# A change to a kernel

A Trainium2 kernel in Tile. Each change is traced through the code before it is run; then its result is given, and at the end why.

## The inputs

From the reference program:

~~~python
D_MODEL = 1024
BATCH = 1
SEQ = 512
DEPTH = 1
DEC_BATCH = 8
DEC_SEQ = 1
PAST_LEN = 1024
PAGE_SIZE = 128
N_HEADS = 8
HEAD_DIM = 64
KV_HEADS = 2
GQA_GROUP = N_HEADS // KV_HEADS
D_ATTN = N_HEADS * HEAD_DIM
D_CONV = D_MODEL - D_ATTN
D_KV = KV_HEADS * HEAD_DIM
CMP_BLOCK = 32
CMP_STRIDE = 16
CMP_RATIO = CMP_BLOCK // CMP_STRIDE
CMP_HIDDEN = HEAD_DIM
SLC_BLOCK = 64
SLC_TOPN = 16
N_LOCAL_BLOCKS = 2
WINDOW = 512
FORCED_SCORE = 1e4
CONV_WIDTH = 31
N_EXPERT_GROUPS = 4
EXPERTS_PER_GROUP = 8
N_EXPERTS = N_EXPERT_GROUPS * EXPERTS_PER_GROUP
D_EXPERT = 256
MOE_TOPK = 2
Q_BLOCK = 128
EPS = 1e-6
NEG_INF = -1e30
D_IN = D_ATTN + 6 * D_KV + 3 * N_HEADS + 2 * D_CONV
kernel_name = 'hymba_nsa_conformer_hmoe_step'
~~~

## The kernel

This version passes the check below. Parts that the changes do not touch are left out, as marked.

~~~python
from contextlib import ExitStack
import ml_dtypes
import numpy as np
import concourse.bass as bass
import concourse.tile as tile
from concourse import mybir
F32 = mybir.dt.float32
BF16 = mybir.dt.bfloat16
F32R = mybir.dt.float32r
I32 = mybir.dt.int32
AF = mybir.ActivationFunctionType
ALU = mybir.AluOpType
AX = mybir.AxisListType
# ... lines 14 to 17 left out
SEQ, D, NB, DH, NE, DE = 512, 1024, 8, 64, 32, 256
NT = SEQ + NB
CAP = 64
NF = 6
# ... lines 22 to 34 left out
WOC, WOI, FI = 2, 2, (0, 0, 0, 0)
QUEUE = "wsC sq C wsA gw new r0 r1 r2 r3"
FILL, FILLC = 3, 4
PRE = (7, 2, 5)
HV = 4
OV0 = NE + HV
MAXX = 16
NBLK = OV0 + MAXX
BIG = 8192.0
# ... lines 44 to 46 left out
UP = 5
# ... lines 48 to 81 left out
def _route():
    p = np.arange(128)
    e32 = np.arange(32)[None, :]
    su, al = np.zeros((128, 34)), np.zeros((128, 34))
# ... lines 86 to 102 left out
_RC, _ROFF = _route()
def layout(x):
# ... lines 105 to 121 left out
    col = lambda v: v.reshape(4, 128).T
# ... lines 123 to 160 left out
def body(tc, I, O, dbg=lambda *a: None):
    nc = tc.nc
    es = ExitStack()
    def pool(name, bufs=1, **kw):
        return es.enter_context(tc.tile_pool(name=name, bufs=bufs, **kw))
    V, S, G, PE, SP = nc.vector, nc.scalar, nc.gpsimd, nc.tensor, nc.sync
    cp = pool("cp")
# ... lines 168 to 174 left out
    def small(name, n=256):
        return e2.tile([128, 264], F32, tag="a1", bufs=6, name=name)[:, :n]
    def mid(name, n=512):
        return e2.tile([128, 512], F32, tag="b2", bufs=4, name=name)[:, :n]
    def acc(name, shape=(128, 512)):
        return ps.tile(list(shape), F32, tag="A", bufs=4, name=name)
    def tps(name, shape=(128, 512)):
        return ps.tile(list(shape), F32, tag="T", bufs=2, name=name)
    def lng(name, shape=(128, 512)):
        return ps.tile(list(shape), F32, tag="O", bufs=2, name=name)
    turn = [0]
    mark = {}
    def evac(out, in_, scale=None, eng=None):
        if eng is None:
            eng = "VS"[turn[0] % 2]
            turn[0] += 1
        if eng == "S":
            mark["S"] = S.activation(out, in_, AF.Copy, scale=1.0 if scale is None else scale)
        elif scale is None:
            mark["V"] = V.tensor_copy(out, in_)
        else:
            mark["V"] = V.tensor_scalar(out, in_, scale, None, op0=ALU.mult)
    def carve(t):
        at = [0]
# ... lines 199 to 207 left out
    CI = cp.tile([128, _EARLY], F32, name="CI")
# ... lines 209 to 212 left out
    w2 = pke[:, 32:96]
# ... lines 214 to 219 left out
    def K(name):
        if name in _ROFF:
            a, n, half_ = _ROFF[name]
            return RC[:, a:a + n].bitcast(BF16) if half_ else RC[:, a:a + n]
        a, n = _OFF[name]
        return (CI if name == "pio" else CA)[:, a:a + n]
    ident, sel = CI[:, 0:128], CI[:, 128:256]
# ... lines 227 to 230 left out
    def load_raw(kind, pr, hs=(0, 1)):
# ... lines 232 to 285 left out
    def rsq(out, in_, scale, eps, n, m=128):
# ... lines 287 to 296 left out
    class Comp:
# ... lines 298 to 300 left out
        def flip(self, h, sp, R):
            n, b = self.n, self.base(h)
            if sp == 0:
                self.T[h] = (page("cTs") if n == 128 else mid("cTp")).rearrange("p (c s k n) -> p c s k n", c=2, s=4, k=2)
            for c in range(2):
                p = tps("cT", (128, 4, n))
                for j in range(4):
                    s8, k = 2 * sp + j // 2, j % 2
                    PE.transpose(p[:, j, :], R[b:b + n, c, k, 2 * s8:2 * s8 + 2, :], ident[b:b + n, b:b + n])
                evac(self.T[h][:, c, 2 * sp:2 * sp + 2].rearrange("p s k n -> p (s k) n"), p, eng=None if n == 128 else "S")
# ... lines 311 to 318 left out
        def close(self):
            n, pr, hid = self.n, self.pr, self.hid
            nx = small("nx", 2 * n).rearrange("p (k n) -> p k n", k=2)
            S.activation(nx, pr[1], AF.Copy)
            pre = small("pre", 2 * n).rearrange("p (k n) -> p k n", k=2)
            V.scalar_tensor_tensor(pre[:, :, 0:n - 1], pr[0][:, :, 0:n - 1], pbias, nx[:, :, 1:n], op0=ALU.add, op1=ALU.add)
            S.activation(nx[:, :, 0:n - 1], pre[:, :, 0:n - 1], AF.Tanh, scale=0.5)
            V.scalar_tensor_tensor(hid[:, :, 0:n - 1], nx[:, :, 0:n - 1], 1.0, pre[:, :, 0:n - 1], op0=ALU.add, op1=ALU.mult)
    def reorder(pr, h):
        R = page("cR").rearrange("p (c k s d) -> p c k s d", c=2, k=2, s=8)
# ... lines 329 to 352 left out
        S.activation(th4, c4, AF.Tanh, scale=0.5)
        cs4 = small("cs4")
        V.scalar_tensor_tensor(cs4, th4, 1.0, c4, op0=ALU.add, op1=ALU.mult)
# ... lines 356 to 398 left out
    for j in range(len(units) + 2):
        if j < len(units):
            pr, h, sp = units[j]
            ahead_to(EN + 1 + int(EV * j))
            if sp == 0:
                R = reorder(pr, h)
            comps[pr].flip(h, sp, R)
        if j == 1:
            pb = tps("pb", (128, 1))
# ... lines 408 to 442 left out
        V.tensor_tensor(lo, full, hi, op=ALU.subtract)
    def input_tile(i):
        for hh in range(2):
            p = tps("xT")
# ... lines 447 to 450 left out
            for j in range(4):
                c = 4 * hh + j
                o, s_ = full[:, 128 * j:128 * j + 128], p[:, 128 * j:128 * j + 128]
# ... lines 454 to 461 left out
        S.activation(jk, x, AF.Square, accum_out=st[:, 0:1])
# ... lines 463 to 472 left out
        V.tensor_scalar(wdwh, wdw, 0.5, None, op0=ALU.mult)
# ... lines 474 to 497 left out
    def conv(blk):
# ... lines 499 to 502 left out
        for k in range(29, -1, -1):
            s_ = 30 - k
# ... lines 505 to 519 left out
        V.tensor_tensor(sT_, sT_, wk.unsqueeze(2).to_broadcast([128, 4, 8, 30]), op=ALU.mult)
        V.tensor_reduce(ys, sT_, axis=AX.X, op=ALU.add)
# ... lines 522 to 528 left out
        for blk in range(4):
# ... lines 530 to 542 left out
        PE.matmul(p, sq, one, start=True, stop=True)
# ... lines 544 to 591 left out
        for blk in range(4):
# ... lines 593 to 666 left out
    V.tensor_scalar(gate, gate, 0.5, 0.5, op0=ALU.mult, op1=ALU.add)
# ... lines 668 to 683 left out
    for blk in range(4):
# ... lines 685 to 687 left out
    for g in range(4):
# ... lines 689 to 694 left out
        for h, (a, b) in enumerate(halves):
            evac(qT[:, g, a:b], pq[h][:, :260], 0.125, "S")
        catch_up(AL[2 + g])
        if g == AG:
            plus_one_times(4, g2q)
            mrow = dr.tile([4, 1024], F32, name="mrow")
            for r in range(4):
                SP.dma_start(mrow.rearrange("i (c r j) -> r i c j", r=4, j=32)[r:r + 1],
# ... lines 703 to 707 left out
        if g == CN:
            with tc.issue_after(op.ins):
                centre()
                for h in range(2):
                    cpr.flip(h, 0, rawp)
                    cpr.flip(h, 1, rawp)
    for pr in range(4):
        t = page(f"win{pr}")
        SP.dma_start(t, I["WIN"][pr])
# ... lines 717 to 719 left out
    for k in range(2):
        o = qb[64 * k:64 * k + 64, :, 0:16].rearrange("p r (b k g) -> p r b k g", b=2, k=2)[:, :, :, k, :]
        V.tensor_copy(o, qT[64 * k:64 * k + 64, :, 512:520].rearrange("p g (r b) -> p r b g", b=2))
    knT, Pc, imT, msl, Pn = dec(128), dec(128), dec(128), dec(128), dec(128)
# ... lines 724 to 730 stand in the diff
    def softmax(P, gcol):
        st = e2.tile([128, 4], F32, name="sst", tag="sst", bufs=4)
        V.tensor_reduce(st[:, 0:1], P, axis=AX.X, op=ALU.max, negate=True)
        S.activation(P, P, AF.Exp, bias=st[:, 0:1], accum_out=st[:, 1:2])
        V.reciprocal(st[:, 2:3], st[:, 1:2])
        if gcol is None:
# ... lines 737 to 739 left out
    def compressed():
        psc = acc("psc", (128, 128))
        for pr in range(4):
            PE.matmul(psc[32 * pr:32 * pr + 32, :], qb[:, pr, :], kcT[:, pr, :], start=True, stop=True)
        V.tensor_tensor(Pc, psc, K("mcmp"), op=ALU.add)
        rc_ = softmax(Pc, None)
        V.tensor_scalar(Pc, Pc, rc_, None, op0=ALU.mult)
    def block_scores():
        pim = tps("pim", (128, 128))
        PE.matmul(pim, Pc, K("gg"), start=True, stop=True)
        evac(imT, pim)
    def selection():
        pim2 = tps("pim2", (128, 17))
        PE.matmul(pim2, imT, K("ov"), start=True, stop=True)
# ... lines 754 to 756 left out
        V.tensor_reduce(sc[:, 0:1], cand[:, 0], axis=AX.X, op=ALU.min)
        V.scalar_tensor_tensor(cand[:, 1], cand[:, 0], sc[:, 0:1], K("io14"), op0=ALU.is_equal, op1=ALU.mult)
# ... lines 759 to 764 left out
    def gates_new():
        pkn = tps("pkn", (128, 128))
        PE.transpose(pkn, kvs[:, 0:128], ident)
        evac(knT, pkn)
        pgt = tps("pgt", (128, 24))
        PE.matmul(pgt, K("eg"), kgs, start=True, stop=True)
        ghm = e2.tile([128, 3, 8], F32, name="ghm", bufs=1)
        V.tensor_tensor(ghm, pgt.rearrange("p (r h) -> p r h", r=3), K("hm").unsqueeze(1).to_broadcast([128, 3, 8]), op=ALU.mult)
        V.tensor_reduce(gs, ghm, axis=AX.X, op=ALU.add)
        V.tensor_scalar(gs, gs, 0.5, 0.5, op0=ALU.mult, op1=ALU.add)
    def scores_new():
        psn = acc("psn", (128, 64))
        for pr in range(4):
            PE.matmul(psn[32 * pr:32 * pr + 32, :], qb[:, pr, :], knT[:, 32:96], start=True, stop=True)
        evac(sn, psn, None, "S")
        V.memset(Pn, 0.0)
    def mix_compressed():
        V.tensor_scalar(Pc, Pc, gs[:, 0:1], None, op0=ALU.mult)
        pcT = tps("pcT", (128, 128))
        PE.transpose(pcT, Pc, ident)
        PcT = mid("PcT", 128)
        evac(PcT, pcT)
        for pr in range(4):
            PE.matmul(po[32 * pr:32 * pr + 32, :], PcT[:, 32 * pr:32 * pr + 32], Vc[:, pr, :], start=True, stop=False)
    def chunks(h):
        for sp in range(2):
            cpr.add(h, sp)
        if h:
            cpr.close()
    def router_weights():
# ... lines 795 to 800 stand in the diff
            PE.matmul(pbw, B2T[:, 32 * c + 8:32 * c + 9].to_broadcast([128, 128]), wrg[:, c, :], start=(c == 0), stop=(c == 7))
        V.tensor_tensor(bw, pbw, b36, op=ALU.add)
    def compressed_prompt():
        V.memset(kcbd, 0.0)
        pk = acc("pkp", (128, 32))
        for k in range(2):
            PE.matmul(pk[64 * k:64 * k + 64, :], w2[0:64], hidp[0:64, k, :], start=True, stop=True)
        for k in range(2):
            V.tensor_scalar(kcbd[64 * k:64 * k + 64, 32 * k:32 * k + 32], pk[64 * k:64 * k + 64, :], 0.5, None, op0=ALU.mult)
        pvv = acc("pvp", (32, 128))
        for k in range(2):
            PE.matmul(pvv[:, 64 * k:64 * k + 64], hidp[64:128, k, :], w2[64:128], start=True, stop=True)
        evac(Vcp, pvv, 0.5, "S")
    def keys_turned(br):
        p = tps("kTp")
        for i in range(4):
            PE.transpose(p[:, 128 * i:128 * i + 128], kv12[:, br, i, 0:128], ident)
        evac(KF[:, br], p)
# ... lines 819 to 821 left out
    def scores(kind, n, mask, noff):
        P = page("Ps", 2056) if kind == "SLC" else Pwin
        todo = []
        def close():
            sb, pr, kT, pS = todo.pop(0)
            PE.matmul(pS[32 * pr:32 * pr + 32, :], qb[:, pr, :], kT, start=True, stop=True)
            if pr == 3:
                V.tensor_tensor(P[:, 512 * sb:512 * sb + 512].rearrange("p (s c) -> p s c", s=4), pS.rearrange("p (s c) -> p s c", s=4),
                                mask.unsqueeze(1).to_broadcast([128, 4, 128]), op=ALU.add)
# ... lines 831 to 864 left out
    T = dict(spread=spread, im=block_scores, sel=selection, gn=gates_new, sn=scores_new, mc=mix_compressed, c0=lambda: chunks(0),
# ... lines 866 to 891 left out
    for pr in range(4):
        PE.matmul(po[32 * pr:32 * pr + 32, :], PnT[:, 32 * pr:32 * pr + 32], kvs[:, 128:256], start=False, stop=True)
    nw = O[8][0].rearrange("b (n s) c k d -> b n s (c k d)", s=8)
    for pr in range(4):
# ... lines 896 to 910 left out
    V.tensor_tensor(oTs[:, :, 0:8], oTr[:, :, 0:8], gat.unsqueeze(2).to_broadcast([128, 4, 8]), op=ALU.mult)
    dbg("oTr", oTr)
    wo = {}
    def load_wo(*js):
        for j in js:
            t = page(f"wo{j}")
            SP.dma_start(t, I["WO"][j])
            wo[j] = t.rearrange("p (g n) -> p g n", g=4)
    ahead = {j: [] for j in range(NF)}
    def fetch(n):
        for j in range(NF):
            while n and len(ahead[j]) < 3:
                nm, b = ("WG", "WU", "WD")[len(ahead[j])], NE - NF + j
                t = page(f"{nm}{j}")
                SP.dma_start(t, I[nm][128 * b:128 * b + 128])
                ahead[j].append(t)
                n -= 1
    idb = cp.tile([128, 128], BF16, name="idb")
    cmb = cp.tile([128, 128], BF16, name="cmb")
    with tc.issue_after(mark["V"].ins):
        V.tensor_copy(idb, ident)
        V.tensor_copy(cmb, K("cm"))
    oTp = qT
    half = lambda t, j: t[:, 1024 * j:1024 * j + 1024]
    hrow = dr.tile([NT, 1024], F32, name="hrow")
    xrow = dr.tile([SEQ, 1024], F32, name="xrow")
# ... lines 937 to 942 stand in the diff
        V.memset(zs, 0.0)
        V.tensor_copy(zs[:, :, 0:8], zc[:, :, 512:520])
    def out_new(j):
        pq = acc(("wsA", "wsC")[j], (128, 256))
# ... lines 947 to 954 left out
        evac(pqs[:, j], pq)
        yield
    def conv_out():
        for n in range(2):
            for i in range(4):
                p = lng("woC")
# ... lines 961 to 964 left out
                cx, xh = mid("cx"), x1[i][:, 512 * n:512 * n + 512]
                S.activation(cx, p, AF.Copy, scale=ra[:, 1, i:i + 1])
                G.tensor_tensor(cx, cx, m2b[:, 512 * n:512 * n + 512], op=ALU.mult)
                G.tensor_tensor(xh, xh, cx, op=ALU.add)
# ... lines 969 to 974 left out
    for br in range(2):
        for k, (r, r_) in enumerate(ends):
            S.activation(KS[r, k, br], KF[r, br], AF.Copy)
            S.activation(KS[r_, k, br], KF[r, br], AF.Copy)
        for k, (r, r_) in enumerate(ends):
            V.tensor_tensor(KL[r, br], KF[r, br], KS[r, k, br], op=ALU.subtract)
    def split_q(i):
        t = slice(128 * i, 128 * i + 128)
        for k, (r, r_) in enumerate(ends):
            S.activation(QS[k][r, :, t], qT[r, :, t], AF.Copy)
            V.tensor_tensor(QS[k][r_, :, t], qT[r, :, t], QS[k][r, :, t], op=ALU.subtract)
    ss2 = cp.tile([128, 8], F32, name="ss2")
    rs2 = cp.tile([128, 8], F32, name="rs2")
# ... lines 988 to 990 left out
    def box(*d, half_=False):
        n = int(np.prod(d))
        t = take((n + 1) // 2).bitcast(BF16)[:, :n] if half_ else take(n)
        nm = "abcd"[:len(d)]
        return t.rearrange(f"p ({' '.join(nm)}) -> p {' '.join(nm)}", **dict(zip(nm, d))) if len(d) > 1 else t
    lg = box(5, 36)
    le, eq, eb = (e2.tile([128, 2, 32], F32, name=nm, bufs=1) for nm in ("le", "eq", "eb"))
    OH = box(5, 2, 32, half_=True)
    Cb = box(5, 32, half_=True)
    rk = box(3, 10)
    t8 = box(2, 8)
    sel3 = box(10, 3)
    kk = box(10)
# ... lines 1004 to 1009 stand in the diff
    def route_start():
        G.memset(onb, 1.0)
        V.memset(lg[:, 4], 0.0)
    order = [4, 0, 1, 2, 3]
    def first(out, x, n, m, s_):
        V.tensor_reduce(m, x, axis=AX.X, op=ALU.max)
        t = eq[:, 0, :n]
        V.scalar_tensor_tensor(t, x, m, K("rev")[:, :n], op0=ALU.is_equal, op1=ALU.mult)
        V.tensor_reduce(s_, t, axis=AX.X, op=ALU.max)
        if out is not None:
            V.tensor_scalar(out, t, s_, None, op0=ALU.is_equal)
    def choose(i):
        if i == 4:
            V.tensor_tensor(lg[:32, 4], plg[4][:32], b36[:32], op=ALU.add)
        else:
            V.tensor_tensor(lg[:, i], plg[i], lg[:, i], op=ALU.add)
            V.scalar_tensor_tensor(lg[:, i], lg[:, i], rs2[:, i:i + 1], bw, op0=ALU.mult, op1=ALU.add)
        v = lambda k: sm[:, k, i:i + 1]
        first(None, lg[:, i, 0:4], 4, v(0), v(7))
        ng = eb[:, 0, 0:4]
        V.tensor_scalar(ng, eq[:, 0, :4], v(7), NEG, op0=ALU.not_equal, op1=ALU.mult)
        x, x2 = le[:, 0], le[:, 1]
        V.tensor_tensor(x.rearrange("p (g e) -> p g e", g=4), lg[:, i, 4:36].rearrange("p (g e) -> p g e", g=4),
                        ng.unsqueeze(2).to_broadcast([128, 4, 8]), op=ALU.add)
        first(OH[:, i, 0], x, 32, v(1), v(7))
        V.scalar_tensor_tensor(x2, OH[:, i, 0], 3 * NEG, x, op0=ALU.mult, op1=ALU.add)
        first(OH[:, i, 1], x2, 32, v(2), v(7))
# ... lines 1037 to 1052 stand in the diff
        for j in range(2):
            V.tensor_scalar(Rs[:, i, j], K("slot"), r_[:, j:j + 1], None, op0=ALU.is_equal)
        s3 = sel3[:, 2 * i:2 * i + 2]
        V.tensor_scalar(s3[:, :, 0], k, 0.0, None, op0=ALU.is_equal)
        V.tensor_scalar(s3[:, :, 1], k, 1.0, None, op0=ALU.is_equal)
# ... lines 1058 to 1066 stand in the diff
        V.tensor_tensor(x1s, x1s, m4[:, 2], op=ALU.mult)
        V.tensor_tensor(x1s, x1s, xs4, op=ALU.add)
        dbg("x1s", x1s)
        quarter_rstd(rs2[:, 4:5], x1s, 1.0 / D, EPS)
# ... lines 1071 to 1079 stand in the diff
        for c in range(8):
            PE.matmul(ql_[:32, :], h2sT[:, 32 * c:32 * c + 32], wrg[:, c, :], start=(c == 0), stop=(c == 7))
        V.tensor_tensor(wA, wrg, A2T.unsqueeze(2).to_broadcast([128, 8, 36]), op=ALU.mult)
        yield
        route_start()
        choose(4)
        yield
        place(4)
        yield
    def project(i, n):
        pA = lng("woA")
        for g in range(4):
            PE.matmul(pA, oTp[:, g, 128 * i:128 * i + 128], wo[2 * n][:, g], start=(g == 0), stop=(g == 3))
# ... lines 1093 to 1098 stand in the diff
        p = tps("h2T")
        for j in range(4):
            PE.transpose(p[:, 128 * j:128 * j + 128], xh[:, 128 * j:128 * j + 128], ident)
        xT = mid("x1T")
        evac(xT, p, eng="S")
        yield
        plg[i] = tps("plg", (128, 36))
        for c in range(4):
            PE.matmul(plg[i], xT[:, 128 * c:128 * c + 128], wA[:, 4 * n + c, :], start=(c == 0), stop=(c == 3))
        if n == 0:
            S.activation(lg[:, i], plg[i], AF.Copy)
    def rows(i):
        for n in range(2):
            yield from project(i, n)
            yield
# ... lines 1114 to 1126 stand in the diff
        S.activation(sqs, oTr.unsqueeze(2).to_broadcast([128, 4, 4, 32]), AF.Square)
        f = fold(sqs.rearrange("p g r b -> p g (r b)"), G)
        yield
        row_stats(0, 4, f)
        yield
    def gate_wo():
        for n in range(2):
            G.tensor_tensor(wo[2 * n], wo[2 * n], m2b[:, 512 * n:512 * n + 512].unsqueeze(1).to_broadcast([128, 4, 512]), op=ALU.mult)
# ... lines 1135 to 1144 left out
                yield True
    fills = queue()
    def fill(n=None):
        if n is None:
            n = FILL
# ... lines 1150 to 1156 stand in the diff
        if i < 3:
            split_q(i + 1)
        if i == WOC:
            load_wo(1, 3)
            w1_, w2_ = page("mA"), page("mB")
            (m2b, A2b), (B2b, pqs) = [(half(t, 0), half(t, 1)) for t in (w1_, w2_)]
            h2b = [m2b, pqs]
            pqs = pqs[:, 0:512].rearrange("p (j f) -> p j f", j=2)
            SP.dma_start(m2b, mrow[0:1, :].to_broadcast([128, 1024]))
            x1p = [page("x1a"), page("x1b")]
            x1 = [half(x1p[i // 2], i % 2) for i in range(4)]
            for a in range(4):
                SP.dma_start(x1[a], I["X"][a])
# ... lines 1170 to 1177 stand in the diff
        if br == 1:
            tile_start(i)
        L = 128 * (i + 1)
        nh = (4, 2, 1, 1)[i]
        P = [page("P").rearrange("p (g t) -> p g t", g=4) for _ in range(2)]
        st = [e2.tile([128, 3, 4], F32, name="ast", tag="ast", bufs=6) for _ in range(2)]
        for h0 in range(0, 4, nh):
            pS = [acc("pSp"), acc("pSp")]
            q_, heads = slice(128 * i, 128 * i + 128), [(g, (g - h0) * L) for g in range(h0, h0 + nh)]
            both = [(k, slice(64 * k, 64 * k + 64)) for k in range(2)]
# ... lines 1188 to 1199 left out
            for k in range(2):
                V.tensor_reduce(st[k][:, 0, h0:h0 + nh], pS[k][:, :nh * L].rearrange("p (h l) -> p h l", h=nh),
                                axis=AX.X, op=ALU.max, negate=True)
# ... lines 1203 to 1254 left out
    def part_c(i, Pc):
# ... lines 1256 to 1260 left out
        for k in range(2):
            pT = tps("pTc", (32, 4, 128))
            for g in range(4):
                PE.transpose(pT[:, g, :], Pc[:, k, g, :], ident)
            PT = mid("PTc")
            evac(PT[:32].rearrange("p (g t) -> p g t", g=4), pT)
# ... lines 1267 to 1270 left out
        V.tensor_tensor(oTp[:, :, 128 * i:128 * i + 128], oTv, gat.unsqueeze(2).to_broadcast([128, 4, 128]), op=ALU.mult)
        later.append(lambda i=i, f=fold(sq, G, small("sqf", 128)): row_stats(0, i, f))
# ... lines 1273 to 1285 left out
    fetch(PRE[0])
    fill()
    later.pop()()
    ready.add(3)
# ... lines 1290 to 1410 stand in the diff
        SP.dma_start(m5h[64 * h:64 * h + 64], mrow[3:4, 512 * h:512 * h + 512].to_broadcast([64, 512]))
    def at(W):
        g, u, d = W
        return g.rearrange("p (c f) -> p c f", c=8), u.rearrange("p (c f) -> p c f", c=8), d.rearrange("p (c n) -> p c n", c=2)
    def weights(j):
        if j < NF:
            return at(ahead[j])
        e = nc.values_load(exi[0:1, j - NF:j - NF + 1], engines=[mybir.EngineType.SP], min_val=0, max_val=NE - 1,
                           skip_runtime_bounds_check_because="the positions are a permutation of the experts")
        W = [page(f"eg{j}"), page(f"eu{j}"), page(f"ed{j}")]
        for t, nm in zip(W, ("WG", "WU", "WD")):
            SP.dma_start(t, I[nm][bass.ds(e * 128, 128)])
        return at(W)
    def left(x):
        W = spare[x % len(spare)]
        for t, nm in zip(W, ("WG", "WU", "WD")):
            G.indirect_dma_start(out=t, out_offset=None, in_=I[nm],
                                 in_offset=bass.IndirectOffsetOnAxis(ap=xix[:, x:x + 1], axis=0), bounds_check=NE * 128 - 1, oob_is_err=False)
        return at(W)
# ... lines 1430 to 1436 stand in the diff
        xT = xTs[pr % 2].rearrange("p (c t) -> p c t", c=8)
        p = tps("xTp")
        with in_turn():
# ... lines 1440 to 1446 stand in the diff
        if b not in pgus:
            pgus[b] = acc("pgu", (128, 256))
        with in_turn():
            for c, (h, w) in ((c, hw) for c in cs for hw in enumerate(W[:2])):
                chain[0] = PE.matmul(pgus[b][64 * h:64 * h + 64, :], xT[:, c, 64 * s_:64 * s_ + 64], w[:, c, :], start=(c == 0), stop=(c == 7))
    def hidden(b):
# ... lines 1453 to 1459 stand in the diff
        with in_turn():
            for c in range(2):
                chain[0] = PE.transpose(pT[:, c, :], hd[64:128, 128 * c:128 * c + 128], ident[64:128, 64:128])
        hTs_[b] = small("hTe", 128).rearrange("p (c t) -> p c t", c=2)
        evac(hTs_[b], pT, eng="V")
    def down(b, wd):
        hT_ = hTs_.pop(b)
        pd = acc("pd")
        with in_turn():
            for c, h in ((0, 0), (0, 1), (1, 0), (1, 1)):
                chain[0] = PE.matmul(pd[64 * h:64 * h + 64, :], hT_[:, c, :], wd[:, c, 512 * h:512 * h + 512], start=(c == 0), stop=(c == 1))
        ot = mid("ot")
        V.tensor_scalar(mt, m5h, fl[:, 0, b:b + 1], fl[:, 1, b:b + 1], op0=ALU.mult, op1=ALU.add)
        V.scalar_tensor_tensor(ot, pd, wtb[:, b:b + 1], mt, op0=ALU.mult, op1=ALU.mult)
        st = G.indirect_dma_start(out=yrow[:, :], out_offset=bass.IndirectOffsetOnAxis(ap=six[:, b:b + 1], axis=0), in_=ot, in_offset=None,
                                  bounds_check=4 * NT - 1, oob_is_err=False)
        for o in scat:
            tc.declare_no_dep(st.ins, o.ins, reason="rows of other slots")
        scat.append(st)
    def in_turn():
        return tc.issue_after(chain[0].ins) if chain[0] is not None else ExitStack()
    def run(blocks, asks):
# ... lines 1482 to 1497 stand in the diff
                turned(b // 2 + 1, 1)
            before = b, W[2]
# ... lines 1500 to 1509 stand in the diff
        for _ in range(2 if NF <= j < NF + HV else 1):
            todo.append((len(todo), lambda j=j, hold=hold: hold.setdefault(0, hold.get(0) or weights(j))))
    run(todo, asked)
    gfq = cp.tile([128, 256], F32, name="gfq", tag="c1")
    with tc.issue_after(mark["S"].ins):
        S.dma_start(gfq, I["GFQ"])
    gfb = page("gf")[:, 0:1024]
    SP.dma_start(gfb, I["GF"])
    xt = [page("xt0"), page("xt1")]
    for i in range(4):
        SP.dma_start(half(xt[i // 2], i % 2), xrow[128 * i:128 * i + 128])
    spare = [[page(f"sg{j}"), page(f"su{j}"), page(f"sd{j}")] for j in range(3)]
    nxv = nc.values_load(nxi[0:1, 0:1])
    with tc.If(nxv > 0):
        chain[0] = None
        gather(OV0 // 2)
        run([(b, lambda b=b: left(b - OV0)) for b in range(OV0, NBLK)], asked)
# ... lines 1527 to 1532 left out
    for i in range(4):
        for j in range(2):
            SP.dma_start(half(yt[i], j), ry[128 * i:128 * i + 128, 1024 * j:1024 * j + 1024])
# ... lines 1536 to 1542 left out
        (G if i in GT else V).tensor_tensor(x, x, t, op=ALU.add)
# ... lines 1544 to 1568 left out
        G.tensor_tensor(fs, fs, m5s, op=ALU.mult)
        G.tensor_tensor(fs, fs, x1s, op=ALU.add)
    op = None
    for nm in ORD.split():
        with tc.issue_after(op.ins) if op is not None and nm[0] in ISS else ExitStack():
# ... lines 1574 to 1584 left out
def kernel(**inputs):
# ... lines 1586 to 1588 left out
    arrays, ins, outs = {}, {}, []
    for name, a in layout(inputs).items():
        arrays[f"in_{name}"] = a
        ins[name] = nc.dram_tensor(f"in_{name}", a.shape, mybir.dt.from_np(a.dtype), kind="ExternalInput").ap()
    for i, shape in enumerate(_OUTS):
        outs.append(nc.dram_tensor(f"out_{i}", shape, F32, kind="ExternalOutput").ap())
# ... lines 1595 to 1598 left out
~~~

## The check

Each version is built for the chip and then run in the instruction-level simulator with its race detector on. The run must end, and the outputs must be finite and agree with the reference within bounds. A version can fail by a data race, a semaphore race, a deadlock, NaN or inf, wrong values, a read of memory that it has not written, or a refusal by the build. The simulator fills memory that was never written with NaN and refuses most reads of bytes that still belong to an earlier tile. Tile gives a tile its slot at its first write; tiles of one tag take their slots in the order in which the code first writes them, while other ready work may be reordered; a deadlock over slots is found when the kernel is built.

## Change 1, to the kernel above

~~~diff
--- before.py
+++ after.py
@@ -724,7 +724,7 @@
     gs = cp.tile([128, 3], F32, name="gs")
     sn = e2.tile([128, 64], F32, name="sn", bufs=1)
     po = lng("po", (128, 128))
-    A2T, B2T = cp.tile([128, 8], F32, name="A2T"), small("B2T")
+    A2T, B2c, B2T = cp.tile([128, 8], F32, name="A2T"), cp.tile([128, 8], F32, name="B2c"), small("B2T")
     bw = cp.tile([128, 36], F32, name="bw")
     kcbd = cp.tile([128, 64], F32, name="kcbd")
     Vcp = cp.tile([32, 128], F32, name="Vcp")
@@ -795,6 +795,7 @@
         t = small("A2t")
         V.transpose(t, m4[:, 4])
         V.transpose(B2T, m4[:, 3])
+        V.tensor_copy(B2c, B2T.rearrange("p (c b) -> p c b", c=8)[:, :, 8])
         V.tensor_copy(A2T, t.rearrange("p (c b) -> p c b", c=8)[:, :, 8])
         pbw = acc("pbw", (128, 36))
         for c in range(8):
@@ -937,6 +938,7 @@
     yrow = dr.tile([4 * NT, 512], F32, name="yrow")
     m5s = cp.tile([128, 256], F32, name="m5s")
     x1s = cp.tile([128, 256], F32, name="x1s", tag="c2")
+    b2q = cp.tile([128, 256], F32, name="b2q")
     zs = e2.tile([128, 4, 32], F32, name="zs", bufs=1)
     with tc.issue_after(mark["V"].ins):
         V.tensor_copy(m5s, m4[:, 5])
@@ -1004,6 +1006,8 @@
     sm = box(8, 5)
     Rs = box(5, 2, 128, half_=True)
     BO = box(3, 10, NBLK, half_=True)
+    BS = box(2, 10, NF, half_=True)
+    gix = cp.tile([128, NBLK // 2], I32, name="gix")
     OH3 = BO.rearrange("p f a b -> p (f a b)")[:, :960].rearrange("p (a b c) -> p a b c", a=10, b=3)
     onb = cp.tile([128, 128], BF16, name="onb")
     plg, pps = {}, {}
@@ -1037,16 +1041,20 @@
         if i == 4:
             V.tensor_scalar(OH[:, 4], OH[:, 4], K("valid"), None, op0=ALU.mult)
         V.tensor_tensor(Cb[:, i], OH[:, i, 0], OH[:, i, 1], op=ALU.add)
+        if i == 3:
+            static_part(i)
         pps[i] = tps("pps", (128, 32))
         before = order[:order.index(i)]
         for n, a in enumerate(before):
             PE.matmul(pps[i], onb, Cb[:, a, :], start=(n == 0), stop=False)
         PE.matmul(pps[i], K("trl"), Cb[:, i, :], start=(not before), stop=True)
+    def rank(i):
+        V.tensor_tensor(eb, OH[:, i], pps[i].unsqueeze(1).to_broadcast([128, 2, 32]), op=ALU.mult)
+        V.tensor_reduce(rk[:, 0, 2 * i:2 * i + 2], eb, axis=AX.X, op=ALU.add)
     def place(i):
-        m = eb
-        V.tensor_tensor(m, OH[:, i], pps[i].unsqueeze(1).to_broadcast([128, 2, 32]), op=ALU.mult)
         r, k, r_ = rk[:, 0, 2 * i:2 * i + 2], kk[:, 2 * i:2 * i + 2], rk[:, 1, 2 * i:2 * i + 2]
-        V.tensor_reduce(r, m, axis=AX.X, op=ALU.add)
+        if i != 3:
+            rank(i)
         V.tensor_tensor(t8, r.unsqueeze(2).to_broadcast([128, 2, 8]), K("thr").unsqueeze(1).to_broadcast([128, 2, 8]), op=ALU.is_ge)
         V.tensor_reduce(k, t8, axis=AX.X, op=ALU.add)
         V.scalar_tensor_tensor(r_, k, -64.0, r, op0=ALU.mult, op1=ALU.add)
@@ -1058,9 +1066,31 @@
         V.tensor_scalar(s3[:, :, 2], k, 2.0, -1.0, op0=ALU.is_ge, op1=ALU.mult)
         V.tensor_tensor(OH3[:, 2 * i:2 * i + 2], OH[:, i].unsqueeze(2).to_broadcast([128, 2, 3, 32]),
                         s3.unsqueeze(3).to_broadcast([128, 2, 3, 32]), op=ALU.mult)
+        if i != 3:
+            static_part(i)
         V.scalar_tensor_tensor(k, k, -1.0, s3[:, :, 2], op0=ALU.mult, op1=ALU.mult)
         if i == 4:
             V.tensor_scalar(k, k, K("inv"), None, op0=ALU.add)
+    def static_rows():
+        RsF = small("RsF").bitcast(BF16).rearrange("p (j s) -> p j s", j=4)
+        rank(3)
+        for j in range(2):
+            V.tensor_scalar(RsF[:, j], K("slot"), rk[:, 0, 6 + j:7 + j], None, op0=ALU.is_equal)
+        pf = acc("pf", (128, NF))
+        for n, i in enumerate(order):
+            for j in range(2):
+                for f in range(2):
+                    chain[0] = PE.matmul(pf, RsF[:, j] if i == 3 else Rs[:, i, j], BS[:, f, 2 * i + j],
+                                         start=(n + j + f == 0), stop=(n == 4 and j + f == 2))
+        gf = pf.rearrange("p (a s) -> p a s", s=2)
+        for s_ in range(2):
+            op = V.tensor_scalar(gix[64 * s_:64 * s_ + 64, 0:NF // 2], gf[64 * s_:64 * s_ + 64, :, s_], BIG, None, op0=ALU.add)
+        return op
+    def static_part(i):
+        P_ = slice(NE - NF, NE)
+        o = OH[:, i, :, P_] if i == 3 else OH3[:, 2 * i:2 * i + 2, 0, P_]
+        V.tensor_scalar(BS[:, 0, 2 * i:2 * i + 2], o, K("pio"), None, op0=ALU.mult)
+        V.tensor_scalar(BS[:, 1, 2 * i:2 * i + 2], o, 128.0 * i - BIG, None, op0=ALU.mult)
     def new_rows():
         V.tensor_scalar(pqs[:, 0], pqs[:, 0], ra[:, 0, 4:5], None, op0=ALU.mult)
         V.scalar_tensor_tensor(x1s, pqs[:, 1], ra[:, 1, 4:5], pqs[:, 0], op0=ALU.mult, op1=ALU.add)
@@ -1071,9 +1101,11 @@
         h2s = small("h2s")
         V.scalar_tensor_tensor(h2s, x1s, rs2[:, 4:5], m4[:, 4], op0=ALU.mult, op1=ALU.mult)
         V.tensor_tensor(h2s, h2s, m4[:, 3], op=ALU.add)
+        h2r = small("h2r")
+        V.tensor_tensor(h2r, h2s, b2q, op=ALU.subtract)
         for q in range(4):
             S.dma_start(hrow[512:520, :].rearrange("b (c r j) -> b c r j", r=4, j=32)[:, :, q],
-                        h2s[32 * q:32 * q + 8].rearrange("p (c j) -> p c j", c=8))
+                        h2r[32 * q:32 * q + 8].rearrange("p (c j) -> p c j", c=8))
         h2sT = small("h2sT")
         V.transpose(h2sT, h2s)
         ql_ = plg[4] = tps("plg", (128, 36))
@@ -1093,6 +1125,7 @@
             yield
         xh = x1[i][:, 512 * n:512 * n + 512]
         V.scalar_tensor_tensor(xh, pA, ra[:, 0, i:i + 1], xh, op0=ALU.mult, op1=ALU.add)
+        (V if i + n == 4 else G).tensor_tensor(h2b[i % 2][:, 512 * n:512 * n + 512], xh, A2b[:, 512 * n:512 * n + 512], op=ALU.mult)
         SP.dma_start(xrow[128 * i:128 * i + 128, 512 * n:512 * n + 512], xh)
         S.activation(mid("sqx"), xh, AF.Square, scale=1.0 / 32, accum_out=ss2[:, 2 * i + n:2 * i + n + 1])
         yield
@@ -1114,13 +1147,12 @@
         V.scalar_tensor_tensor(rs2[:, i:i + 1], ss2[:, 2 * i:2 * i + 1], EPS, ss2[:, 2 * i + 1:2 * i + 2], op0=ALU.add, op1=ALU.add)
         G.tensor_tensor(rs2[:, i:i + 1], rs2[:, i:i + 1], mh[:, 0:1], op=ALU.pow)
         h2 = h2b[i % 2]
-        hop = S.activation(h2, x1[i], AF.Copy, scale=rs2[:, i:i + 1])
-        G.tensor_tensor(h2, h2, A2b, op=ALU.mult)
-        G.tensor_tensor(h2, h2, B2b, op=ALU.add)
+        S.activation(h2, h2, AF.Copy, scale=rs2[:, i:i + 1])
         SP.dma_start(hrow[128 * i:128 * i + 128, :], h2)
         choose(i)
         yield
-        place(i)
+        if i < 3:
+            place(i)
         yield
     def stats_new():
         sqs = mid("sqs").rearrange("p (g r b) -> p g r b", g=4, r=4)
@@ -1150,7 +1182,7 @@
         for _ in range(n):
             if not next(fills, False):
                 break
-    later = []
+    later, chain = [], [None]
     m2b = A2b = B2b = h2b = pqs = x1 = None
     def tile_start(i):
         nonlocal m2b, A2b, B2b, h2b, pqs, x1
@@ -1170,8 +1202,11 @@
             ready.add("C")
         if i == WOI:
             load_wo(0, 2)
-            for v, r in ((A2b, 4), (B2b, 3)):
-                SP.dma_start(v, mrow[r - 2:r - 1, :].to_broadcast([128, 1024]))
+            SP.dma_start(A2b, mrow[2:3, :].to_broadcast([128, 1024]))
+            G.memset(B2b, 0.0)
+            for q in range(4):
+                SP.dma_start(b2q[32 * q:32 * q + 8].rearrange("p (c j) -> p c j", c=8),
+                             mrow[1:2, :].rearrange("o (c r j) -> o c r j", r=4, j=32)[:, :, q].to_broadcast([8, 8, 32]))
             ready.add("A")
         fetch(FI[i])
     def part_a(i, br):
@@ -1290,121 +1325,7 @@
     dbg("oTp", oTp[:, :, 0:512])
     fetch(PRE[1])
     fill(1000)
-    fetch(PRE[2])
-    pct = tps("pct", (32, 1))
-    pcb = acc("pcb", (128, 32))
-    for n, i in enumerate(order):
-        PE.matmul(pct, Cb[:, i, :], onb[:, 0:1], start=(n == 0), stop=(n == 4))
-    for n, i in enumerate(order):
-        PE.matmul(pcb, onb, Cb[:, i, :], start=(n == 0), stop=(n == 4))
-    hl = cp.tile([32, 12], BF16, name="hl")
-    V.scalar_tensor_tensor(hl[:, 0:1], pct, 64.0, K("dmask")[:32], op0=ALU.is_gt, op1=ALU.mult)
-    V.tensor_tensor(hl[:, 1:2], K("dmask")[:32], hl[:, 0:1], op=ALU.subtract)
-    V.tensor_scalar(hl[:, 4:12], K("thr")[:32], pct, None, op0=ALU.is_lt)
-    with nc.allow_low_precision(reason="a whole number up to 8"):
-        V.tensor_reduce(hl[:, 2:3], hl[:, 4:12], axis=AX.X, op=ALU.add)
-    px = acc("px", (128, 3, 33))
-    col = lambda k: hl[:, k:k + 1].to_broadcast([32, 128])
-    PE.matmul(px[:, 0, :], col(0), K("su")[:32, :33], start=True, stop=True)
-    PE.matmul(px[:, 1, :], col(1), K("su")[:32, :33], start=True, stop=False)
-    PE.matmul(px[:, 1, :], col(0), K("al")[:32, :33], start=False, stop=True)
-    PE.matmul(px[:, 2, :], col(2), K("su")[:32, :33], start=True, stop=True)
-    T = cp.tile([128, 3, 32], BF16, name="T")
-    hB = cp.tile([128, 32], F32, name="hB")
-    q = cp.tile([128, 4, 33], F32, name="q")
-    D_, P_ = slice(0, NE - NF), slice(NE - NF, NE)
-    with tc.issue_after(mark["V"].ins):
-        V.tensor_copy(T[:, 0, P_], K("eio")[:, :NF])
-    V.memset(hB, 0.0)
-    V.tensor_scalar(hB[:, D_], pcb[:, D_], 64.0, None, op0=ALU.is_gt)
-    V.tensor_copy(q[:, 0:3], px)
-    rh, ql, nx = q[:, 0], q[:, 1], q[:, 2]
-    w = q[:, 3, :32]
-    V.tensor_tensor(w, rh[:, :32], ql[:, :32], op=ALU.subtract)
-    V.tensor_tensor(w, w, hB, op=ALU.mult)
-    V.tensor_tensor(w, w, ql[:, :32], op=ALU.add)
-    pos = cp.tile([128, 32], F32, name="pos")
-    with tc.issue_after(mark["V"].ins):
-        V.tensor_copy(pos[:, P_], K("eio")[:, :NF])
-    V.tensor_scalar(pos[:, D_], w[:, D_], float(NF), None, op0=ALU.add)
-    V.scalar_tensor_tensor(T[:, 0, D_], w[:, D_], float(HV), pos[:, D_], op0=ALU.min, op1=ALU.add)
-    V.scalar_tensor_tensor(hB, rh[:, :32], float(HV), hB, op0=ALU.is_lt, op1=ALU.mult)
-    ov = cp.tile([128, 33], F32, name="ov")
-    V.scalar_tensor_tensor(ov, rh, float(HV), nx, op0=ALU.min, op1=ALU.subtract)
-    V.scalar_tensor_tensor(w, T[:, 0], 1.0 - OV0, ov[:, :32], op0=ALU.add, op1=ALU.add)
-    V.tensor_tensor(w, w, hB, op=ALU.mult)
-    V.scalar_tensor_tensor(T[:, 1], w, float(OV0), ov[:, :32], op0=ALU.add, op1=ALU.subtract)
-    V.scalar_tensor_tensor(T[:, 2], ov[:, :32], 1.0 - OV0, hB, op0=ALU.add, op1=ALU.add)
-    V.tensor_tensor(OH3, OH3, T.unsqueeze(1).to_broadcast([128, 10, 3, 32]), op=ALU.mult)
-    bk = box(10)
-    V.tensor_reduce(bk, OH3.rearrange("p a f e -> p a (f e)"), axis=AX.X, op=ALU.add)
-    V.tensor_tensor(bk, bk, kk, op=ALU.add)
-    V.tensor_tensor(BO[:, 0], K("blk").unsqueeze(1).to_broadcast([128, 10, NBLK]), bk.unsqueeze(2).to_broadcast([128, 10, NBLK]), op=ALU.is_equal)
-    S.activation(BO[:, 1], BO[:, 0], AF.Copy, scale=K("pio"))
-    V.tensor_tensor(BO[:, 2], BO[:, 0], K("ti").unsqueeze(2).to_broadcast([128, 10, NBLK]), op=ALU.mult)
-    pb = acc("ptb", (128, 3, NBLK))
-    for f in (1, 2):
-        for a in range(10):
-            PE.matmul(pb[:, 0, :], Rs[:, a // 2, a % 2], BO[:, f, a], start=(f == 1 and a == 0), stop=(f == 2 and a == 9))
-    gix = cp.tile([128, NBLK // 2], I32, name="gix")
-    six = cp.tile([128, NBLK], I32, name="six")
-    wtb = cp.tile([128, NBLK], F32, name="wtb")
-    ge = pb[:, 0].rearrange("p (a s) -> p a s", s=2)
-    for s_ in range(2):
-        gi = V.tensor_scalar(gix[64 * s_:64 * s_ + 64], ge[64 * s_:64 * s_ + 64, :, s_], BIG, None, op0=ALU.add)
-    rest = ExitStack()
-    rest.enter_context(tc.issue_after(gi.ins))
-    pe = eb[0:32, 0]
-    V.tensor_tensor(pe, pos[0:32], ident[0:32, 0:32], op=ALU.mult)
-    V.tensor_reduce(t8[0:32, 0, 0:1], pe, axis=AX.X, op=ALU.add)
-    V.tensor_scalar(pe[:, :NE - NF], K("eio")[0:32, NF:32], t8[0:32, 0, 0:1], None, op0=ALU.is_equal)
-    pex = tps("pex", (1, NE - NF))
-    PE.matmul(pex, K("pio")[0:32], pe[:, :NE - NF], start=True, stop=True)
-    exi = cp.tile([1, NE - NF], I32, name="exi")
-    V.tensor_copy(exi, pex)
-    for a in range(5):
-        PE.matmul(pb[:, 1, :], Rs[:, a, 1], BO[:, 0, 2 * a + 1], start=(a == 0), stop=(a == 4))
-    t6 = box(NBLK)
-    V.tensor_scalar(t6, pb[:, 1], 2.0, K("half"), op0=ALU.mult, op1=ALU.add)
-    V.scalar_tensor_tensor(six, pb[:, 0], 4.0, t6, op0=ALU.mult, op1=ALU.add)
-    fl = cp.tile([128, 2, NBLK], F32, name="fl")
-    V.tensor_scalar(fl[:, 0], pb[:, 0], SEQ - BIG, None, op0=ALU.is_lt)
-    V.tensor_scalar(fl[:, 1], pb[:, 0], SEQ - BIG, None, op0=ALU.is_ge)
-    V.tensor_tensor(lg[:, :, 0:4], lg[:, :, 0:4], sm[:, 0].unsqueeze(2).to_broadcast([128, 5, 4]), op=ALU.subtract)
-    S.activation(lg[:, :, 0:4], lg[:, :, 0:4], AF.Exp)
-    V.tensor_reduce(sm[:, 3], lg[:, :, 0:4], axis=AX.X, op=ALU.add)
-    V.tensor_tensor(sm[:, 4], sm[:, 2], sm[:, 1], op=ALU.subtract)
-    S.activation(sm[:, 4], sm[:, 4], AF.Exp)
-    V.scalar_tensor_tensor(sm[:, 5], sm[:, 4], 1.0, sm[:, 3], op0=ALU.add, op1=ALU.mult)
-    w2 = rk[:, 0].rearrange("p (i j) -> p i j", j=2)
-    V.reciprocal(w2[:, :, 0], sm[:, 5])
-    V.tensor_tensor(w2[:, :, 1], w2[:, :, 0], sm[:, 4], op=ALU.mult)
-    for f in range(3):
-        h_ = box(10, half_=True)
-        V.tensor_copy(h_, rk[:, 0])
-        if f < 2:
-            V.tensor_tensor(rk[:, 0], rk[:, 0], h_, op=ALU.subtract)
-        F = BO[:, 1 + f] if f < 2 else small("F2", 5 * NBLK).bitcast(BF16).rearrange("p (a b) -> p a b", a=10)
-        V.tensor_tensor(F, BO[:, 0], h_.unsqueeze(2).to_broadcast([128, 10, NBLK]), op=ALU.mult)
-        for a in range(10):
-            lastw = PE.matmul(pb[:, 2, :], Rs[:, a // 2, a % 2], F[:, a], start=(f == 0 and a == 0), stop=(f == 2 and a == 9))
-    V.tensor_copy(wtb, pb[:, 2])
-    xe = small("xe", MAXX * 16).bitcast(BF16).rearrange("p (a b) -> p a b", b=32)
-    xr = small("xr", 2 * MAXX).rearrange("p (a b) -> p a b", a=2)
-    xi = K("blk")[:, :MAXX]
-    V.tensor_scalar(ov, ov, -1.0, None, op0=ALU.mult)
-    V.tensor_tensor(xe, ov[:, 0:32].unsqueeze(1).to_broadcast([128, MAXX, 32]), xi.unsqueeze(2).to_broadcast([128, MAXX, 32]), op=ALU.is_le)
-    V.tensor_reduce(xr[:, 0], xe, axis=AX.X, op=ALU.add)
-    V.tensor_scalar(xr[:, 1], xi, ov[:, 32:33], 64.0, op0=ALU.is_ge, op1=ALU.mult)
-    V.scalar_tensor_tensor(xr[:, 0], xr[:, 0], -1.0, xr[:, 1], op0=ALU.add, op1=ALU.add)
-    xix = cp.tile([128, MAXX], I32, name="xix")
-    V.tensor_scalar(xix, xr[:, 0], 128.0, K("pio"), op0=ALU.mult, op1=ALU.add)
-    nxi = cp.tile([1, 1], I32, name="nxi")
-    V.tensor_copy(nxi, ov[0:1, 32:33])
-    rest.close()
-    dbg("gix", gix)
-    dbg("six", six)
-    dbg("wtb", wtb)
+    fetch(3 * NF - sum(PRE[:2]) - sum(FI))
     xg, xTs = [A2b, B2b], h2b
     m5h, mt = (cp.tile([128, 512], F32, name=nm, tag=tg) for nm, tg in (("m5h", "c3"), ("mt", "c4")))
     for h in range(2):
@@ -1430,7 +1351,7 @@
     def gather(pr):
         G.indirect_dma_start(out=xg[pr % 2], out_offset=None, in_=hrow[:, :],
                              in_offset=bass.IndirectOffsetOnAxis(ap=gix[:, pr:pr + 1], axis=0), bounds_check=NT - 1, oob_is_err=False)
-    def turned(pr, hh):
+    def turned(pr, hh, then=None):
         if hh == 0 and pr + 1 not in asked:
             gather(pr + 1)
         x = xg[pr % 2]
@@ -1440,7 +1361,9 @@
             for j in range(4):
                 c = 4 * hh + j
                 chain[0] = PE.transpose(p[:, 128 * j:128 * j + 128], x[:, 128 * c:128 * c + 128], ident)
-        evac(xT[:, 4 * hh:4 * hh + 4].rearrange("p a b -> p (a b)"), p)
+        with tc.issue_after(then.ins) if then is not None else ExitStack():
+            mark["V"] = V.tensor_tensor(xT[:, 4 * hh:4 * hh + 4], p.rearrange("p (a b) -> p a b", a=4),
+                                        B2c[:, 4 * hh:4 * hh + 4].unsqueeze(2).to_broadcast([128, 4, 128]), op=ALU.add)
     def up(b, W, cs):
         s_ = b % 2
         xT = xTs[b // 2 % 2].rearrange("p (c t) -> p c t", c=8)
@@ -1453,7 +1376,7 @@
         pgu = pgus.pop(b)
         hd = hds[b] = small("hd")
         S.activation(hd[64:128], pgu[0:64], AF.Silu)
-        V.tensor_tensor(hd[64:128], pgu[64:128], hd[64:128], op=ALU.mult)
+        return V.tensor_tensor(hd[64:128], pgu[64:128], hd[64:128], op=ALU.mult)
     def flip(b):
         hd = hds.pop(b)
         pT = tps("hTp", (128, 2, 64))
@@ -1482,16 +1405,17 @@
         before = None
         for n, (b, W) in enumerate(blocks):
             W = W()
-            if n == 0:
+            if n == 0 and b:
                 turned(b // 2, 0)
                 turned(b // 2, 1)
-            up(b, W, range(0, UP))
-            if before:
-                flip(before[0])
-            up(b, W, range(UP, 8))
-            if b % 2 and n + 1 < len(blocks):
-                turned(b // 2 + 1, 0)
-            hidden(b)
+            if b > 1:
+                up(b, W, range(0, UP))
+                if before:
+                    flip(before[0])
+                up(b, W, range(UP, 8))
+                if b % 2 and n + 1 < len(blocks):
+                    turned(b // 2 + 1, 0)
+                hidden(b)
             if before:
                 down(*before)
             if b % 2 and n + 1 < len(blocks):
@@ -1500,10 +1424,146 @@
         flip(before[0])
         down(*before)
     pgus, hds, hTs_, scat = {}, {}, {}, []
-    chain = [lastw]
-    asked = {0, OV0 // 2, NBLK // 2}
+    asked = {0, 1, OV0 // 2, NBLK // 2}
+    gi = static_rows()
     gather(0)
-    fetch(3 * NF - sum(PRE) - sum(FI))
+    gather(1)
+    rest = ExitStack()
+    rest.enter_context(tc.issue_after(gi.ins))
+    pct = tps("pct", (32, 1))
+    pcb = acc("pcb", (128, 32))
+    for n, i in enumerate(order):
+        PE.matmul(pct, Cb[:, i, :], onb[:, 0:1], start=(n == 0), stop=(n == 4))
+    for n, i in enumerate(order):
+        PE.matmul(pcb, onb, Cb[:, i, :], start=(n == 0), stop=(n == 4))
+    hl = cp.tile([32, 12], BF16, name="hl")
+    V.scalar_tensor_tensor(hl[:, 0:1], pct, 64.0, K("dmask")[:32], op0=ALU.is_gt, op1=ALU.mult)
+    V.tensor_tensor(hl[:, 1:2], K("dmask")[:32], hl[:, 0:1], op=ALU.subtract)
+    V.tensor_scalar(hl[:, 4:12], K("thr")[:32], pct, None, op0=ALU.is_lt)
+    with nc.allow_low_precision(reason="a whole number up to 8"):
+        V.tensor_reduce(hl[:, 2:3], hl[:, 4:12], axis=AX.X, op=ALU.add)
+    px = acc("px", (128, 3, 33))
+    col = lambda k: hl[:, k:k + 1].to_broadcast([32, 128])
+    PE.matmul(px[:, 0, :], col(0), K("su")[:32, :33], start=True, stop=True)
+    PE.matmul(px[:, 1, :], col(1), K("su")[:32, :33], start=True, stop=False)
+    PE.matmul(px[:, 1, :], col(0), K("al")[:32, :33], start=False, stop=True)
+    with in_turn():
+        chain[0] = PE.matmul(px[:, 2, :], col(2), K("su")[:32, :33], start=True, stop=True)
+    T = cp.tile([128, 3, 32], BF16, name="T")
+    hB = cp.tile([128, 32], F32, name="hB")
+    q = cp.tile([128, 4, 33], F32, name="q")
+    D_, P_ = slice(0, NE - NF), slice(NE - NF, NE)
+    with tc.issue_after(mark["V"].ins):
+        V.tensor_copy(T[:, 0, P_], K("eio")[:, :NF])
+    V.memset(hB, 0.0)
+    V.tensor_scalar(hB[:, D_], pcb[:, D_], 64.0, None, op0=ALU.is_gt)
+    V.tensor_copy(q[:, 0:3], px)
+    rh, ql, nx = q[:, 0], q[:, 1], q[:, 2]
+    w = q[:, 3, :32]
+    V.tensor_tensor(w, rh[:, :32], ql[:, :32], op=ALU.subtract)
+    V.tensor_tensor(w, w, hB, op=ALU.mult)
+    V.tensor_tensor(w, w, ql[:, :32], op=ALU.add)
+    pos = cp.tile([128, 32], F32, name="pos")
+    with tc.issue_after(mark["V"].ins):
+        V.tensor_copy(pos[:, P_], K("eio")[:, :NF])
+    V.tensor_scalar(pos[:, D_], w[:, D_], float(NF), None, op0=ALU.add)
+    V.scalar_tensor_tensor(T[:, 0, D_], w[:, D_], float(HV), pos[:, D_], op0=ALU.min, op1=ALU.add)
+    V.scalar_tensor_tensor(hB, rh[:, :32], float(HV), hB, op0=ALU.is_lt, op1=ALU.mult)
+    ov = cp.tile([128, 33], F32, name="ov")
+    V.scalar_tensor_tensor(ov, rh, float(HV), nx, op0=ALU.min, op1=ALU.subtract)
+    V.scalar_tensor_tensor(w, T[:, 0], 1.0 - OV0, ov[:, :32], op0=ALU.add, op1=ALU.add)
+    V.tensor_tensor(w, w, hB, op=ALU.mult)
+    V.scalar_tensor_tensor(T[:, 1], w, float(OV0), ov[:, :32], op0=ALU.add, op1=ALU.subtract)
+    V.scalar_tensor_tensor(T[:, 2], ov[:, :32], 1.0 - OV0, hB, op0=ALU.add, op1=ALU.add)
+    pe = eb[0:32, 0]
+    V.tensor_tensor(pe, pos[0:32], ident[0:32, 0:32], op=ALU.mult)
+    V.tensor_reduce(t8[0:32, 0, 0:1], pe, axis=AX.X, op=ALU.add)
+    V.tensor_scalar(pe[:, :NE - NF], K("eio")[0:32, NF:32], t8[0:32, 0, 0:1], None, op0=ALU.is_equal)
+    pex = lng("pex", (1, NE - NF))
+    with in_turn():
+        chain[0] = PE.matmul(pex, K("pio")[0:32], pe[:, :NE - NF], start=True, stop=True)
+    exi = cp.tile([1, NE - NF], I32, name="exi")
+    op = V.tensor_copy(exi, pex)
+    rest.close()
+    turned(0, 0, op)
+    turned(0, 1, mark["V"])
+    up(0, at(ahead[0]), range(8))
+    rest = ExitStack()
+    rest.enter_context(tc.issue_after(mark["V"].ins))
+    place(3)
+    V.tensor_tensor(OH3, OH3, T.unsqueeze(1).to_broadcast([128, 10, 3, 32]), op=ALU.mult)
+    bk = box(10)
+    V.tensor_reduce(bk, OH3.rearrange("p a f e -> p a (f e)"), axis=AX.X, op=ALU.add)
+    V.tensor_tensor(bk, bk, kk, op=ALU.add)
+    V.tensor_tensor(BO[:, 0], K("blk").unsqueeze(1).to_broadcast([128, 10, NBLK]), bk.unsqueeze(2).to_broadcast([128, 10, NBLK]), op=ALU.is_equal)
+    S.activation(BO[:, 1], BO[:, 0], AF.Copy, scale=K("pio"))
+    op = V.tensor_tensor(BO[:, 2], BO[:, 0], K("ti").unsqueeze(2).to_broadcast([128, 10, NBLK]), op=ALU.mult)
+    rest.close()
+    with tc.issue_after(op.ins):
+        op = hidden(0)
+    up(1, at(ahead[1]), range(0, UP))
+    flip(0)
+    up(1, at(ahead[1]), range(UP, 8))
+    rest = ExitStack()
+    rest.enter_context(tc.issue_after(mark["V"].ins))
+    pb = acc("ptb", (128, 3, NBLK))
+    rest.enter_context(tc.issue_after(chain[0].ins))
+    for f in (1, 2):
+        for a in range(10):
+            chain[0] = PE.matmul(pb[:, 0, :], Rs[:, a // 2, a % 2], BO[:, f, a], start=(f == 1 and a == 0), stop=(f == 2 and a == 9))
+    six = cp.tile([128, NBLK], I32, name="six")
+    wtb = cp.tile([128, NBLK], F32, name="wtb")
+    ge = pb[:, 0].rearrange("p (a s) -> p a s", s=2)
+    for s_ in range(2):
+        V.tensor_scalar(gix[64 * s_:64 * s_ + 64, NF // 2:], ge[64 * s_:64 * s_ + 64, NF // 2:, s_], BIG, None, op0=ALU.add)
+    for a in range(5):
+        PE.matmul(pb[:, 1, :], Rs[:, a, 1], BO[:, 0, 2 * a + 1], start=(a == 0), stop=(a == 4))
+    t6 = small("t6", NBLK)
+    V.tensor_scalar(t6, pb[:, 1], 2.0, K("half"), op0=ALU.mult, op1=ALU.add)
+    V.scalar_tensor_tensor(six, pb[:, 0], 4.0, t6, op0=ALU.mult, op1=ALU.add)
+    fl = cp.tile([128, 2, NBLK], F32, name="fl")
+    V.tensor_scalar(fl[:, 0], pb[:, 0], SEQ - BIG, None, op0=ALU.is_lt)
+    V.tensor_scalar(fl[:, 1], pb[:, 0], SEQ - BIG, None, op0=ALU.is_ge)
+    V.tensor_tensor(lg[:, :, 0:4], lg[:, :, 0:4], sm[:, 0].unsqueeze(2).to_broadcast([128, 5, 4]), op=ALU.subtract)
+    S.activation(lg[:, :, 0:4], lg[:, :, 0:4], AF.Exp)
+    V.tensor_reduce(sm[:, 3], lg[:, :, 0:4], axis=AX.X, op=ALU.add)
+    V.tensor_tensor(sm[:, 4], sm[:, 2], sm[:, 1], op=ALU.subtract)
+    S.activation(sm[:, 4], sm[:, 4], AF.Exp)
+    V.scalar_tensor_tensor(sm[:, 5], sm[:, 4], 1.0, sm[:, 3], op0=ALU.add, op1=ALU.mult)
+    w2 = rk[:, 0].rearrange("p (i j) -> p i j", j=2)
+    V.reciprocal(w2[:, :, 0], sm[:, 5])
+    V.tensor_tensor(w2[:, :, 1], w2[:, :, 0], sm[:, 4], op=ALU.mult)
+    for f in range(3):
+        h_ = box(10, half_=True)
+        V.tensor_copy(h_, rk[:, 0])
+        if f < 2:
+            V.tensor_tensor(rk[:, 0], rk[:, 0], h_, op=ALU.subtract)
+        F = BO[:, 1 + f] if f < 2 else small("F2", 5 * NBLK).bitcast(BF16).rearrange("p (a b) -> p a b", a=10)
+        V.tensor_tensor(F, BO[:, 0], h_.unsqueeze(2).to_broadcast([128, 10, NBLK]), op=ALU.mult)
+        for a in range(10):
+            chain[0] = PE.matmul(pb[:, 2, :], Rs[:, a // 2, a % 2], F[:, a], start=(f == 0 and a == 0), stop=(f == 2 and a == 9))
+    op = V.tensor_copy(wtb, pb[:, 2])
+    rest.close()
+    turned(1, 0, op)
+    hidden(1)
+    rest = ExitStack()
+    rest.enter_context(tc.issue_after(mark["V"].ins))
+    xe = small("xe", MAXX * 16).bitcast(BF16).rearrange("p (a b) -> p a b", b=32)
+    xr = small("xr", 2 * MAXX).rearrange("p (a b) -> p a b", a=2)
+    xi = K("blk")[:, :MAXX]
+    V.tensor_scalar(ov, ov, -1.0, None, op0=ALU.mult)
+    V.tensor_tensor(xe, ov[:, 0:32].unsqueeze(1).to_broadcast([128, MAXX, 32]), xi.unsqueeze(2).to_broadcast([128, MAXX, 32]), op=ALU.is_le)
+    V.tensor_reduce(xr[:, 0], xe, axis=AX.X, op=ALU.add)
+    V.tensor_scalar(xr[:, 1], xi, ov[:, 32:33], 64.0, op0=ALU.is_ge, op1=ALU.mult)
+    V.scalar_tensor_tensor(xr[:, 0], xr[:, 0], -1.0, xr[:, 1], op0=ALU.add, op1=ALU.add)
+    xix = cp.tile([128, MAXX], I32, name="xix")
+    V.tensor_scalar(xix, xr[:, 0], 128.0, K("pio"), op0=ALU.mult, op1=ALU.add)
+    nxi = cp.tile([1, 1], I32, name="nxi")
+    V.tensor_copy(nxi, ov[0:1, 32:33])
+    rest.close()
+    dbg("gix", gix)
+    dbg("six", six)
+    dbg("wtb", wtb)
     todo = []
     for j in range(NE):
         hold = {}
~~~

### Trace

1. The hunks in order.
 - `B2c` [128,8] is added in `cp` and copied from `B2T` in `router_weights`.
 - `b2q` [128,256] F32 is added in `cp`.
 - `BS` (bf16 box 2×10×6) is added; `gix` is allocated earlier.
 - `choose(3)` calls `static_part(3)`; `rank` is split from `place`; `static_rows` and `static_part` are new (`pf` on PSUM tag A, `RsF` on tag a1).
 - `new_rows` computes `h2r` from `h2s` and `b2q` and sends it to `hrow`.
 - `project` writes `h2b`; the row tail only scales it; `place(3)` is deferred.
 - `tile_start`: `B2b` gets a memset instead of a load, and `b2q` gets four DMAs.
 - The routing block moves behind `gather(0)`, `gather(1)`; `pex` moves to tag O, `t6` to tag a1.
 - `turned` adds `B2c` while evacuating; `run` skips the work already done for blocks 0 and 1.

2. `B2c`. `V.tensor_copy(B2c, B2T.rearrange(...)[:, :, 8])` follows `V.transpose(B2T, m4[:, 3])` and reads 8 columns into [128,8]. The bias is applied after the transpose as `B2c[:, 4*hh:4*hh+4]` broadcast to [128,4,128], the shape of `p` viewed with a=4. Writer precedes reader; shapes agree.

3. `static_part`. NE=32 and NF=6 give `P_`=26..31. `BS[:, 0]` holds `pio` times the one-hot and `BS[:, 1]` holds 128·i−8192. For i=0, 1, 4 these are −8192, −8064, −7680; all fit bf16's 8 significant bits. For i=3 the full one-hot is used and `RsF` compares `slot` with the whole rank, so ranks of 64 or more match nothing. The other tiles use `OH3[..., 0, P_]`, masked by k=0. Each part of `BS` is written before `static_rows` reads it.

4. `pf` group. The first trip n=j=f=0 has start set, a middle trip has both flags clear, and the last trip n=4, j=f=1 has stop set: 20 matmuls, one group, one bank. `gf` is [128,3,2] and fills `gix[:, 0:3]` on 64 partitions at a time. An empty slot yields 0+8192, beyond NT−1=519, so the gather drops that row.

5. Dropped rows leave old data in the destinations. Could that be unwritten memory? `xg = [A2b, B2b]`: `A2b` is loaded from `mrow[2:3]`, and `B2b`, no longer loaded, has `G.memset(B2b, 0.0)`. Both are full in all 128 partitions, so leftover rows are finite.

6. `h2b` order. `h2b[0]` is `m2b`, which `gate_wo` and `conv_out` read; the queue string puts "C" and "gw" before "r0". `h2b[1]` covers the bytes of `pqs`, read by "new", also ahead of r1. The next use of each half follows the `hrow` DMA of tile i−2, a dependency of the same tile. No unordered access.

7. `run` by hand. b=0: `n == 0 and b` is false, `b > 1` is false, and `before=(0,W)`. b=1: `down(0)` pops `hTs_[0]`, made by the earlier `flip(0)`; then `turned(1,1)`. b=2: `up`, with `flip(1)` using the earlier `hidden(1)`. `turned(1,0)` asks gather 2 from `gix` column 2, already filled. At the overflow run b=36 is nonzero, so both `turned` calls occur. Each pop has its push.

8. PSUM slots of tag A (4): pf, pcb, px, pgu0, pgu1, ptb. pgu1 takes pf's slot after the `gix` reads; ptb takes pcb's after `hB`. Those reads do not depend on the later tiles. `pps[3]` holds one of two T slots until `rank(3)`, which precedes `pct`. The `issue_after` edges all point to earlier instructions. No cycle appears. `fetch` now totals 7+2+9=18 pages before use, so `ahead[0]` and `ahead[1]` have three each.

9. `place(3)` late: it needs `rk[:, 0, 6:8]` from `rank(3)`; `pe` overwrites `eb` after that, and `place(3)` no longer uses `eb`. The `OH3` product with `T` follows it in code. `pex` is [1,26] on a lng slot, fitting one bank. These close.

10. `b2q`. Which bytes are written? The only writers of the new name are the four DMAs to `b2q[32 * q:32 * q + 8]`. q=0 writes partitions 0–7, q=1 writes 32–39, q=2 writes 64–71, q=3 writes 96–103: 32 of 128 partitions, 256 columns each. The source is `mrow[1:2]` in (c r j) order, broadcast to [8,8,32], and agrees with the `hrow` store layout.

11. Which bytes are read? `V.tensor_tensor(h2r, h2s, b2q, op=ALU.subtract)` takes the whole tile: 128 partitions × 256 columns. Partitions 8–31, 40–63, 72–95 and 104–127 have no writer. Does another statement fill them? The neighbouring memset names `B2b`, which is half of page `mB`, not `b2q`. The allocation `cp.tile([128, 256], F32, name="b2q")` carries no shared tag, so no earlier tile of that tag put values there. Every line added by the change is in the diff, so no left-out line can name `b2q`.

12. Does it matter that only `h2r[32*q:32*q+8]` goes to `hrow`? The output values are untouched: lanes are independent in the Trainium skill's description of VectorE. The instruction still reads 96 partitions that were never written. The simulator holds NaN there. The check counts this read of unwritten memory as a failure by itself. Elsewhere padding is filled: `V.memset(zs, 0.0)` precedes the copy into its first 8 columns.

13. Weighing. The new arithmetic, slot order and gather order close in steps 2 to 9. The space total cannot be formed; the growth is about 1 KiB per partition. The full-tile subtraction over a partly loaded `b2q` happens on every schedule, inside `new_rows`, before the block work. The forecast is a stop at a read of never-written bytes.

Verdict before the run: it reads memory that it has not written, or goes out of bounds (chance of passing: 18 in 100).

### Result

The version read memory that it had not written, or went out of bounds.

~~~text
RuntimeError: Attempt to read data for sbuf tensor b2q_2900 (id: 237) accessed memory that's partially uninitialized
~~~

## Trying a fix

Steps 10 to 12 found this fault. `b2q_2900` is the tile `b2q`, whose four DMAs fill 32 of 128 partitions while the `h2r` subtraction reads all 128. The repair writes the other 96 before the DMAs; a memset at the head of the same branch does so and keeps the subtraction whole.

~~~diff
--- before.py
+++ after.py
@@ -1205,4 +1205,5 @@
             SP.dma_start(A2b, mrow[2:3, :].to_broadcast([128, 1024]))
             G.memset(B2b, 0.0)
+            G.memset(b2q, 0.0)
             for q in range(4):
                 SP.dma_start(b2q[32 * q:32 * q + 8].rearrange("p (c j) -> p c j", c=8),
~~~

The memset covers all 128 partitions and 256 columns, and the four DMAs overlap it, so Tile makes them wait for it; the subtraction then follows both. No space and no slot is added. The remaining risk is a second fault hidden behind the first: the instruction orders fixed by `issue_after` in the moved routing block, the slots of tag a1 or T, or the total of SBUF, which the build has already accepted. Chance of passing: 82 in 100.

The patched version passed the check.

The run confirms that filling `b2q` before its four DMAs removes the fault. The patched version was not run on a chip. The patch removes the unwritten read and keeps the change whole, at the price of one more GpSimd memset that the DMAs wait for. The rows sent to `hrow` are the same with and without it, so it only satisfies the check. Its place is not "at the head of the same branch": `load_wo(0, 2)`, the `A2b` load and the `B2b` memset come first. By the code, four subtractions over the loaded strips would also do; that form was not run.

## Why change 1 failed

The deciding rule is the check's own: a VectorE instruction's read of memory that the version has not written fails, whether or not the values read are used later. Before the change, `new_rows` stored `h2s` directly, so no partly loaded tile entered its arithmetic.

Only the checker objects to this fault. The stores to `hrow` take exactly the loaded partitions, and the Trainium skill's VectorE page says that each partition lane is an independent pipeline with no cross-lane path. Leftover bytes in the other partitions would stay in rows of `h2r` that the printed code never reads. The failing version on a chip was not run.

The trace in hindsight. The forecast was right, and by the right cause. Steps 10 and 11 decided it, and both hold; step 12 correctly kept the spare rows apart from the rows sent to `hrow`. Step 8 on slots and step 6 on the queue's turns touch code that is partly left out. The failing version had already been built, which rules out a deadlock over slots, but its run stopped at `b2q` and could not settle the rest. The patched version, with a memset as its one added line, passed, which settles in the simulator the gathers and block order of steps 3 to 9 on the paths that this run took.

To carry over. When a change adds a tile that is loaded in strips of partitions, compare the bytes that all earlier writes have filled with those that each instruction reads, even if only the loaded strips are used afterwards.
